# A change to a kernel

A Trainium2 kernel in raw Bass. Each change is traced through the code before it is run; then its result is given, and at the end why.

## The inputs

From the reference program:

~~~python
D_MODEL = 1024
BATCH = 1
SEQ = 512
DEPTH = 1
DEC_BATCH = 8
DEC_SEQ = 16
PAST_LEN = 256
CHUNK = 64
N_META = 16
META_CHUNK = -1
Q_BLOCK = 128
D_CONV = D_MODEL
CONV_W = 3
N_HEADS = 8
D_QK = 64
D_V = 2 * D_QK
D_ATTN = N_HEADS * D_V
PROJ_SIZES = (D_CONV, D_CONV, D_CONV, N_HEADS * 2 * D_QK, N_HEADS * 2 * D_QK, D_ATTN, D_MODEL, D_MODEL)
PROJ_SPLITS = (D_CONV, 2 * D_CONV, 3 * D_CONV, 3 * D_CONV + N_HEADS * 2 * D_QK, 3 * D_CONV + N_HEADS * 4 * D_QK, 3 * D_CONV + N_HEADS * 4 * D_QK + D_ATTN, 3 * D_CONV + N_HEADS * 4 * D_QK + D_ATTN + D_MODEL)
D_PROJ = 3 * D_CONV + N_HEADS * 4 * D_QK + D_ATTN + 2 * D_MODEL
N_GROUPS = 4
EXP_PER_GROUP = 8
N_EXPERTS = N_GROUPS * EXP_PER_GROUP
TOP_K_INNER = 2
D_EXPERT = D_MODEL // 4
ALPHA = (2.0 * DEPTH) ** 0.25
BETA = (8.0 * DEPTH) ** -0.25
LN_EPS = 1e-5
RMS_EPS = 1e-5
kernel_name = 'hybrid_conv_diffattn_hmoe_stream_step'
_drawn_inputs = setup_inputs
def setup_inputs(seed: int = 0) -> dict:
    key = jax.random.key(seed)
    ks = jax.random.split(key, 24)
    nrm = jax.random.normal
    f32 = jnp.float32
    return {
        'x_prompt': nrm(ks[0], (BATCH, SEQ, D_MODEL), f32),
        'x_sample': nrm(ks[1], (DEC_BATCH, DEC_SEQ, D_MODEL), f32),
        'cache_k': nrm(ks[2], (DEPTH, DEC_BATCH, N_META + PAST_LEN, N_HEADS, 2 * D_QK), f32),
        'cache_v': nrm(ks[3], (DEPTH, DEC_BATCH, N_META + PAST_LEN, N_HEADS, D_V), f32),
        'state_conv': nrm(ks[4], (DEPTH, DEC_BATCH, CONV_W - 1, D_CONV), f32),
        'meta_tokens': nrm(ks[5], (N_META, D_MODEL), f32),
        'w_in': nrm(ks[6], (DEPTH, D_MODEL, D_PROJ), f32) * D_MODEL ** -0.5,
        'conv_w': nrm(ks[7], (DEPTH, CONV_W, D_CONV), f32) * CONV_W ** -0.5,
        'lambda_qk': nrm(ks[8], (DEPTH, 4, D_QK), f32) * 0.1,
        'subln_g': 1.0 + 0.02 * nrm(ks[9], (DEPTH, D_V), f32),
        'w_branch': nrm(ks[10], (DEPTH, 2, D_CONV, D_MODEL), f32) * D_CONV ** -0.5,
        'w_out': nrm(ks[11], (DEPTH, D_MODEL, D_MODEL), f32) * (D_MODEL ** -0.5 * BETA),
        'ln1_g': 1.0 + 0.02 * nrm(ks[12], (DEPTH, D_MODEL), f32),
        'ln1_b': 0.02 * nrm(ks[13], (DEPTH, D_MODEL), f32),
        'w_group': nrm(ks[14], (DEPTH, D_MODEL, N_GROUPS), f32) * D_MODEL ** -0.5,
        'b_group': 0.01 * nrm(ks[15], (DEPTH, N_GROUPS), f32),
        'w_router': nrm(ks[16], (DEPTH, D_MODEL, N_EXPERTS), f32) * D_MODEL ** -0.5,
        'b_router': 0.01 * nrm(ks[17], (DEPTH, N_EXPERTS), f32),
        'w_gate_up': nrm(ks[18], (DEPTH, N_EXPERTS, D_MODEL, 2 * D_EXPERT), f32) * D_MODEL ** -0.5,
        'w_down': nrm(ks[19], (DEPTH, N_EXPERTS, D_EXPERT, D_MODEL), f32) * (D_EXPERT ** -0.5 * BETA),
        'ln2_g': 1.0 + 0.02 * nrm(ks[20], (DEPTH, D_MODEL), f32),
        'ln2_b': 0.02 * nrm(ks[21], (DEPTH, D_MODEL), f32),
    }
def setup_inputs(seed=0):
    import zlib
    import numpy as np
    out = dict(_drawn_inputs(seed))
    spreads = {}
    factors = {'subln_g': 6.148, 'b_group': 174.034, 'b_router': 8.0, 'ln2_g': 25.573, 'ln2_b': 23.831}
    for name, (base, spread) in spreads.items():
        noise = np.random.default_rng([zlib.crc32(name.encode()), seed]).standard_normal(out[name].shape)
        drawn = base * np.exp(spread * noise) if base else spread * noise
        out[name] = jnp.asarray(drawn.astype(out[name].dtype))
    for name, factor in factors.items():
        out[name] = (out[name] * factor).astype(out[name].dtype)
    return out
~~~

## The kernel

This version passes the check below. Parts that the changes do not touch are left out, as marked.

~~~python
from contextlib import ExitStack
import concourse.bass as bass
import numpy as np
from concourse import mybir
F32 = mybir.dt.float32
F32R = mybir.dt.float32r
U32 = mybir.dt.uint32
I32 = mybir.dt.int32
ALU = mybir.AluOpType
ACT = mybir.ActivationFunctionType
AX = mybir.AxisListType
P = 128
D = 1024
KT = D // P
META, SEQ, STREAMS, NEW, PAST = 16, 512, 8, 16, 256
SAMPLE = STREAMS * NEW
T = META + SEQ + SAMPLE
TOK = SEQ + SAMPLE
HALF = T // 2
TB = TOK // P
QB = SEQ // P
# ... lines 22 to 32 left out
SPARE = (2 * TOK) // (P + 1)
# ... lines 34 to 37 left out
UNITS = ["h", "cg", "bg", "gc", "ga", "k", "v", "q"]
NU = len(UNITS)
# ... lines 40 to 64 left out
def slab(nc, ctx, name, floats):
    base = (nc.sbuf_base + 31) // 32 * 32
    ctx.enter_context(nc.sbuf_tensor(name, [P, floats], F32))
    return lambda name, shape, dt, at: nc.alloc_sbuf_tensor_at(name, shape, dt, offset=base + 4 * at)
def project_and_attend(nc, d, keep):
    with ExitStack() as ctx:
        sb = lambda name, shape, dt=F32: ctx.enter_context(nc.sbuf_tensor(name, shape, dt))
        pb = lambda name, shape: ctx.enter_context(nc.psum_tensor(name, shape, F32))
        sem = lambda name: ctx.enter_context(nc.semaphore(name))
# ... lines 74 to 77 left out
        hi_place, lo_place = slab(nc, ctx, "hi_slab", 3 * 17 * P), slab(nc, ctx, "lo_slab", 3 * 9 * P + 2 * T + TOK)
        ya_hi, ya_lo = hi_place("ya_hi", [P, KT, TOK], F32R, 0), lo_place("ya_lo", [P, KT, TOK], F32R, 0)
        k_cache, v_cache = hi_place("k_cache", [P, 17, P], F32, 0), hi_place("v_cache", [P, 17, P], F32, 17 * P)
        kcT = hi_place("kcT", [P, 17 * P], F32, 34 * P)
        probT = lo_place("probT", [P, 2, 4 * P], F32, 0)
        at = 3 * 9 * P
        h_buf, u_buf, conv = (lo_place(*x) for x in (("h_buf", [P, T], F32, at), ("u_buf", [P, T], F32, at + T), ("conv", [P, TOK], F32, at + 2 * T)))
        u_hist = sb("u_hist", [P, STREAMS, NEW + 2])
        u_last = sb("u_last", [P, KT, 18])
        hist_T = sb("hist_T", [P, KT, 19])
        taps = hist_T[:, :, 16:19]
        gate = sb("gate", [P, 2, TOK])
        kT, vT, qT = sb("kT", [P, T]), sb("vT", [P, T]), sb("qT", [P, TOK])
        q_maps = sb("q_maps", [P, STREAMS, 32])
        k_rows, v_rows = sb("k_rows", [P, 6, P]), sb("v_rows", [P, 6, P])
        prob = sb("prob", [P, 2, META + SEQ])
        mix = sb("mix", [P, 2, META + SEQ])
        mixT, mixT_meta = keep["w_out_raw"][:].rearrange("p a b -> p (a b)").rearrange("p (t q) -> p t q", t=QB), sb("mixT_meta", [96, SEQ], F32R)
        v_meta, meta_mask = sb("v_meta", [96, P], F32R), sb("meta_mask", [P, 1])
        o_rows, row_scale = sb("o_rows", [P, 2, P]), sb("row_scale", [P, 2])
        neg_max, row_sum = sb("neg_max", [P, 2]), sb("row_sum", [P, 2])
        inv = sb("inv", [P, 4])
        lam = sb("lam", [P, 8])
        lam_in, lam_tmp = sb("lam_in", [P, 256]), sb("lam_tmp", [P, 64])
        x_rows = [buf[:, 8 * n:8 * n + 8, :].rearrange("p a b -> p (a b)") for buf in (k_cache, v_cache) for n in range(2)]
        x_rows.append(kcT[:, 0:D])
        meta_rows = kcT[0:META, D:2 * D]
# ... lines 105 to 111 stand in the diff
        meta_T = [bank_t[0:32, 384:512]] * (QB - 1) + [bank_s[0][0:32, 768:896]]
        bank_r = bank_s[1][:, 640:896]
        bank_n = bank_s[0][:, 640:768]
        ident = const[:, C_ID:C_ID + P]
        names = ["ident_in", "const_in", "meta_in", "state_in", "ones_ready", "lam_in_sem", "lam_sums", "lam_exp",
                 "turned", "turned_hi", "turned_lo", "meta_turned", "meta_hi", "meta_lo", "state_turned", "hist_done", "split_hi", "split_lo", "half_done", "hist_ready",
# ... lines 118 to 124 stand in the diff
        gate_stored = [sem("a_gate_stored0"), sem("a_gate_stored1")]
        gate_in = [sem("a_gate_in0"), sem("a_gate_in1")]
        evicted = [sem("a_evicted0"), sem("a_evicted1")]
        scores = [s["scores0"], s["scores1"]]
        max_ready = [s["max_ready0"], s["max_ready1"]]
        exp_done = [s["exp_done0"], s["exp_done1"]]
        block = ctx.enter_context(nc.Block())
        fill_t = lambda i, n: 10 * i - 8 + n
        fill_o = lambda i, n: 7 * i - 7 + n
        rows_t = lambda i, n: n if isinstance(i, int) and i == 0 else fill_t(i, T_ROWS + n)
        fill_s = lambda i, n: 5 * (i - 1) + n
        T_SAMPLE, T_PROMPT, T_ROWS = 3, 4, 8
        O_TURN, O_ROWS, O_SAMPLE, O_PROMPT, O_NORM = 2, 3, 4, 5, 6
        def turns(eng, body, second_branch):
            body(0, True, False)
            body(1, True, True)
            with eng.Fori(2, HEADS) as i:
                body(i, True, True)
            body(HEADS, False, True)
            second_branch(0, 0, False)
            second_branch(0, 1, False)
            with eng.Fori(1, KT // 2 - 1) as q:
                second_branch(q, 0, False)
                second_branch(q, 1, False)
            second_branch(KT // 2 - 1, 0, False)
            second_branch(KT // 2 - 1, 1, True)
        BRANCH = [NU * HEADS, NU * HEADS + KT]
        one = lambda t, x, cols=slice(0, TOK): t[:, bass.ds(x, 1), cols].rearrange("p a t -> p (a t)")
        def columns(u, half):
            first, w = (0, HALF) if UNITS[u] in ("h", "cg", "k", "v") else (META, TOK // 2)
# ... lines 155 to 158 left out
        def _(sp):
# ... lines 160 to 181 left out
            def body(i, units, attend):
                if not units:
# ... lines 184 to 186 left out
                for u, name in enumerate(UNITS):
                    n = NU * i + u
                    src = w_view[:, :, bass.ds(sp.snap(i * P + COL[name]) if not isinstance(i, int) else i * P + COL[name], P)]
                    wait(sp, s["split_lo"], n - 1)
                    if attend or u > 0:
                        sp.dma_start(w_raw[:, u % 2], src).then_inc(w_in_sem[u % 2], 16)
                    if u == 6:
                        for name, buf, done in (("cache_k", k_cache, "k_cache_in"), ("cache_v", v_cache, "v_cache_in")):
# ... lines 195 to 199 left out
                            else:
                                sp.wait_ge(s["o_full"], fill_o(i, O_ROWS) + 1)
# ... lines 202 to 205 left out
            sp.wait_ge(s["o_full"], fill_o(HEADS, O_PROMPT) + 1)
            for k in range(2):
                sp.dma_start(keep["w_out_raw"][:, k], d["w_out"][0, P * k:P * (k + 1), :]).then_inc(keep["w_out_in"][k], 16)
            sp.wait_ge(s["ya_lo_done"], KT)
# ... lines 210 to 217 left out
        def _(pe):
# ... lines 219 to 235 left out
            def warm(n):
                for _ in range(n):
                    pe.matmul(bank_o[:, 0:P], ones[:], ones[:], start=True, stop=True)
# ... lines 239 to 251 left out
            def unit(i, u, attend):
                n = NU * i + u
                pe.wait_ge(s["split_lo"], n + 1)
                first = u == 0 and not attend
                if u == 0 and attend:
                    pe.wait_ge(s["k_cache_in"], 48 * i)
                for half in range(2):
# ... lines 259 to 266 left out
                    for k in range(KT):
# ... lines 268 to 274 left out
                        if u == 0 and attend and (half, k) in CACHE_AT:
                            turn_cache(i, CACHE_AT[half, k])
            def branch_product(br, m, par):
                n = BRANCH[br] + m
                hi, lo, ready = ((x_hi, x_lo, s["yc_lo_done"]), (ya_hi, ya_lo, s["ya_lo_done"]))[br]
                pe.wait_ge(s["split_lo"], n + 1)
                def part(k, half):
                    cols = slice(TOK // 2 * half, TOK // 2 * (half + 1))
                    out = bank_u[half][:, 0:TOK // 2]
# ... lines 284 to 301 left out
            def turn_cache(i, f):
                if f % 2 == 0:
                    bank, full, free, n = bank_t, "t_full", "t_free", fill_t(i, f // 2)
                else:
                    bank, full, free, n = bank_o, "o_full", "o_free", fill_o(i, f // 2) + 1
# ... lines 307 to 310 left out
            def sample_scores(i):
                pe.wait_ge(s["q_maps_ready"], i)
                pe.wait_ge(s["t_free"], fill_t(i, 3))
                pe.wait_ge(s["o_free"], fill_o(i, 2) + 1)
                for g in range(2):
# ... lines 316 to 320 left out
                    pe.matmul(bank_s[g][:, 3 * P:4 * P], q_all, kT[:, META + SEQ:T], start=True, stop=True).then_inc(scores[g], 1)
            def sample_turn(i):
                pe.wait_ge(s["r_free"], 2 * i)
                for g, bank, full, free, n in ((0, bank_t, "t_full", "t_free", fill_t(i, T_SAMPLE)),
                                               (1, bank_o, "o_full", "o_free", fill_o(i, O_TURN) + 1)):
# ... lines 326 to 330 left out
            def sample_values(i):
                pe.wait_ge(s["v_cache_in"], 48 * i)
                pe.wait_ge(s["t_free"], fill_t(i, T_SAMPLE) + 1)
                pe.wait_ge(s["o_free"], fill_o(i, O_ROWS) + 1)
                for g in range(2):
                    cols = slice(P * g, P * (g + 1))
                    for t in range(OWN):
                        for j in range(4):
                            pe.matmul(bank_o[32 * j:32 * (j + 1), cols], probT[:, g, P * t + 32 * j:P * t + 32 * (j + 1)],
                                      v_cache[:, OWN * (4 * g + j) + t, :], start=(t == 0), stop=False)
                    pe.matmul(bank_o[:, cols], probT[:, g, 2 * P:3 * P], v_cache[:, 16, :], start=False, stop=False)
                    last = pe.matmul(bank_o[:, cols], probT[:, g, 3 * P:4 * P], v_rows[:, 4, :], start=False, stop=True)
                last.then_inc(s["o_full"], 1)
            def sample_merge(i):
                pe.wait_ge(s["o_free"], fill_o(i, O_SAMPLE) + 1)
                for g in range(2):
                    last = pe.matmul(bank_o[:, 0:P], o_rows[:, g, :], const[:, C_SPREAD + P * g:C_SPREAD + P * (g + 1)],
                                     start=(g == 0), stop=(g == 1))
                last.then_inc(s["o_full"], 1)
# ... lines 350 to 356 left out
                        last = pe.matmul(bank_s[m][:, 512:w], qT[r, P * b:P * (b + 1)], kT[r, 512:w], start=True, stop=True)
                    last.then_inc(scores[m], 1)
            def prompt_turn(i, b):
                pe.wait_ge(s["mix_ready"], 4 * (i - 1) + b + 1)
                pe.wait_ge(s["t_free"], fill_t(i, T_PROMPT + b))
                wait(pe, s["mix_meta_lo"], 4 * (i - 1) + b)
                for t in range(b + 1):
                    last = pe.transpose(bank_t[:, P * t:P * (t + 1)], mix[:, b % 2, META + P * t:META + P * (t + 1)], ident)
                pe.transpose(meta_T[b], mix[:, b % 2, 0:32], ident).then_inc(s["t_full"], 1)
            def prompt_values(i):
                pe.wait_ge(s["t_free"], fill_t(i, T_PROMPT + QB - 1) + 1)
                pe.wait_ge(s["mix_meta_copied"], 4 * i)
                pe.wait_ge(s["o_free"], fill_o(i, O_PROMPT) + 1)
                pe.wait_ge(s["v_meta_done"], i)
                pe.matmul(bank_o[:], v_meta[:], mixT_meta[:], start=True, stop=False)
                for t in range(QB):
                    last = pe.matmul(bank_o[:, P * t:SEQ], v_rows[:, t, :], mixT[:, t, P * t:SEQ], start=False, stop=(t == QB - 1))
                last.then_inc(s["o_full"], 1)
            def turn_rows(i, n):
                src, u = ((kT, 5), (vT, 6))[n]
                for half in range(2):
                    pe.wait_ge(evicted[half], NU * i + u + 1)
                wait(pe, s["t_free"], rows_t(i, n))
                for t in range(QB):
                    last = pe.transpose(bank_t[:, P * t:P * (t + 1)], src[:, META + P * t:META + P * (t + 1)], ident)
                last.then_inc(s["t_full"], 1)
# ... lines 383 to 392 stand in the diff
                    pe.wait_ge(evicted[half], NU * HEADS)
                    for k in range(4):
                        last = pe.transpose(bank_u[half][0:18, P * k:P * (k + 1)], u_last[:, 4 * half + k, :], ident)
                last.then_inc(s["last_turned"], 1)
            def body(i, units, attend):
                if not units:
                    turn_last()
                for u in range(NU):
                    if units:
                        unit(i, u, attend)
                    elif 1 <= u < 6:
                        branch_product(0, u, u % 2)
                    if attend:
                        if u == 0:
                            if not units:
                                pe.wait_ge(s["k_cache_in"], 48 * i)
                                for f in range(5):
                                    turn_cache(i, f)
                            sample_scores(i)
                            if not units:
                                pe.wait_ge(s["rows_copied"], 1)
                                branch_product(0, 0, 0)
                        if u == 1:
                            sample_turn(i)
                            prompt_scores(i, 0)
                        if u == 2:
                            sample_values(i)
                        if u == 3:
                            sample_merge(i)
                        if 2 <= u <= 5:
                            prompt_turn(i, u - 2)
                        if 2 <= u <= 4:
                            prompt_scores(i, u - 1)
# ... lines 426 to 432 stand in the diff
                        turn_rows(i, u - 6)
            turns(pe, body, lambda q, par, end: branch_product(1, 2 * q + par, par))
        @block.scalar
        def _(act):
            def split(i, u, pair=None):
                n = NU * i + u if pair is None else 2 * pair + u
                act.wait_ge(w_in_sem[u % 2], 16 * ((NU // 2) * i + u // 2 + 1 if pair is None else pair + 1))
                wait(act, s["half_done"], 2 * (n - 1))
                act.copy(w_hi[:, u % 2], w_raw[:, u % 2]).then_inc(s["split_hi"], 1)
            def take_tile(b):
                act.wait_ge(s["turned"], b + 1)
                act.copy(x_hi[:, :, META + P * b:META + P * (b + 1)], bank_s[b % 2][:].rearrange("p (k c) -> p k c", k=KT)).then_inc(s["turned_hi"], 1)
            def take_meta():
                act.wait_ge(s["meta_turned"], 1)
                act.copy(x_hi[:, :, 0:META], bank_t[:, 0:P].rearrange("p (k c) -> p k c", k=KT)).then_inc(s["meta_hi"], 1)
            for rows, src in ((slice(0, 16), d["state_conv"][0].rearrange("s j d -> (s j) d")), (slice(16, 19), d["conv_w"][0])):
                act.dma_start(state_rows[rows], src).then_inc(s["state_in"], 16)
            act.dma_start(state_rows[19:20, 0:P], d["subln_g"]).then_inc(s["state_in"], 16)
            take_tile(0)
            take_meta()
            take_tile(1)
            split(0, 0)
            take_tile(2)
            act.wait_ge(s["state_turned"], 1)
            act.copy(gain[:, 0:1], bank_u[1][:, 19:20])
            act.copy(hist_T[:], bank_u[1][:, 0:20 * KT].rearrange("p (k c) -> p k c", k=KT)[:, :, 0:19]).then_inc(s["hist_done"], 1)
            take_tile(3)
            take_tile(4)
            def evict_half(i, u, half):
                n = NU * i + u
# ... lines 463 to 467 left out
                if name == "h" and half == 0:
                    for x in range(2):
                        wait(act, evicted[x], NU * (i - 1) + 2)
# ... lines 471 to 485 left out
            def store_gate(i, u):
                name = UNITS[u]
                for half in range(2):
                    act.wait_ge(evicted[half], NU * i + u + 1)
                act.dma_start(d["gates"][int(name == "ga"), bass.ds(i, 1)].rearrange("a p t -> p (a t)"),
                              gate[:, int(name == "ga"), :]).then_inc(gate_stored[name == "ga"], 16)
            def take_cache_last(i, f):
                act.wait_ge(s["o_full"], fill_o(i, f // 2) + 1)
                act.copy(kcT[:, 4 * P * f:4 * P * (f + 1)], bank_o[:]).then_inc(s["o_free"], 1)
# ... lines 495 to 498 left out
            def take_probT(i):
                act.wait_ge(s["o_full"], fill_o(i, O_TURN) + 1)
                act.copy(probT[:, 1, :], bank_o[:]).then_inc(s["o_free"], 1)
# ... lines 502 to 513 left out
            def take_output(i, n, first, w):
                act.wait_ge(s["o_full"], fill_o(i, n) + 1)
                act.copy(ya[:, bass.ds(i - 1, 1), first:first + w].rearrange("p a t -> p (a t)"), bank_o[:, 0:w])
                act.activation(square[:, first:first + w], bank_o[:, 0:w], ACT.Square).then_inc(s["o_free"], 1)
            def take_rows(i, n):
# ... lines 519 to 531 left out
                act.dma_start(out[META:META + SEQ, :].rearrange("(b p) c -> p b c", p=P), rows[:, 0:QB, :]).then_inc(s["kv_stored"], 16)
                out = d["new_" + which + "_sample"][0, :, :, bass.ds(i, 1), :].rearrange("s q a c -> (s q) (a c)")
                act.dma_start(out, rows[:, 4, :]).then_inc(s["kv_stored"], 16)
            def take_roots(i):
                act.wait_ge(s["o_full"], fill_o(i, O_NORM) + 1)
                if not (isinstance(i, int) and i == 1):
                    act.wait_ge(s["normed"], i - 1)
                act.activation(root[:, SEQ:TOK], bank_n, ACT.Sqrt, bias=eps[:, 0:1], scale=1.0 / P)
                act.activation(root[:, 0:SEQ], bank_o[:], ACT.Sqrt, bias=eps[:, 0:1], scale=1.0 / P).then_inc(s["o_free"], 1)
            def store_last():
                act.wait_ge(s["last_turned"], 1)
                act.wait_ge(s["o_full"], fill_o(HEADS - 1, O_PROMPT) + 1)
# ... lines 544 to 550 left out
            def split_conv():
                act.wait_ge(s["half_done"], 2 * NU * HEADS)
                act.wait_ge(evicted[0], NU * HEADS)
                act.wait_ge(evicted[1], NU * HEADS)
                for k in range(KT):
                    act.copy(x_hi[:, k, 0:TOK], yc[:, k]).then_inc(s["yc_hi_done"], 1)
            def split_head(k):
                act.wait_ge(s["normed"], k + 1)
                act.copy(ya_hi[:, k], ya[:, k]).then_inc(s["ya_hi_done"], 1)
            def open_gate(br, m, par):
                act.wait_ge(gate_in[par], 16 * (KT // 2 * br + 1) + (16 * (m // 2) if isinstance(m, int) else 8 * (m - par)))
                act.activation(gate[:, par, :], gate[:, par, :], ACT.Sigmoid).then_inc(s["gate_ready"], 1)
            def body(i, units, attend):
                for u in range(NU):
                    if not units and u == 0:
                        take_cache_last(i, 1)
                    if u + 1 < NU:
# ... lines 568 to 570 left out
                    if units and UNITS[u] not in ("cg", "bg"):
                        for half in range(2):
                            if attend and u == 0:
# ... lines 574 to 578 left out
                    if units and not attend and u == 3:
                        act.wait_ge(s["lam_sums"], 1)
                        act.activation(lam[:, 2:4], lam[:, 0:2], ACT.Exp).then_inc(s["lam_exp"], 1)
                    if not units and u > 0:
                        open_gate(0, u, u % 2)
                    if attend:
                        if u == 0:
                            if not units:
# ... lines 587 to 592 left out
                        if 1 <= u <= 4:
                            if u == 1:
                                take_probT(i)
                            if u == 2 and not units:
                                act.wait_ge(s["last_stored"], 32)
                            if u == 3:
                                take_output(i, O_SAMPLE, SEQ, P)
# ... lines 600 to 604 left out
                        if u == 6:
                            take_output(i, O_PROMPT, 0, SEQ)
                        if u == 7:
                            take_roots(i)
                    if not units:
                        for k in {3: (0,), 4: (1,), 5: (2, 3), 6: (4, 5), 7: (6,)}.get(u, ()):
                            split_head(k)
                    if units and u >= 6:
                        take_rows(i, u - 6)
            def second_branch(q, par, end):
# ... lines 615 to 618 left out
                    split(0, 1 - par, BRANCH[1] // 2 + q + par)
                open_gate(1, m, par)
                if end:
                    for half in range(2):
                        cols = slice(TOK // 2 * half, TOK // 2 * (half + 1))
                        act.wait_ge(s["merged_done"], m + half + 1)
                        act.copy(one(x_hi, m, cols), one(yc, m, cols)).then_inc(s["merged_hi"], 1)
                    return
                act.wait_ge(s["merged_done"], m + 1)
                act.copy(one(x_hi, m), one(yc, m)).then_inc(s["merged_hi"], 1)
            turns(act, body, second_branch)
            act.wait_ge(s["kv_stored"], 96 * HEADS)
        @block.vector
        def _(v):
            def split(i, u, pair=None):
                n = NU * i + u if pair is None else 2 * pair + u
                v.wait_ge(s["split_hi"], n + 1)
                v.tensor_tensor(w_lo[:, u % 2], w_raw[:, u % 2], w_hi[:, u % 2].bitcast(F32), ALU.subtract).then_inc(s["split_lo"], 1)
            def take_tile(b):
                at = slice(META + P * b, META + P * (b + 1))
                v.wait_ge(s["turned_hi"], b + 1)
                v.tensor_tensor(x_lo[:, :, at], bank_s[b % 2][:].rearrange("p (k c) -> p k c", k=KT), x_hi[:, :, at].bitcast(F32),
                                ALU.subtract).then_inc(s["turned_lo"], 1)
            def take_meta():
                v.wait_ge(s["meta_hi"], 1)
                v.tensor_tensor(x_lo[:, :, 0:META], bank_t[:, 0:P].rearrange("p (k c) -> p k c", k=KT), x_hi[:, :, 0:META].bitcast(F32),
                                ALU.subtract).then_inc(s["meta_lo"], 1)
# ... lines 646 to 651 stand in the diff
            take_meta()
            take_tile(1)
            split(0, 0)
            for b in range(2, TB):
                take_tile(b)
            def prepare():
                v.tensor_scalar(gain[:, 1:2], gain[:, 0:1], 1.0 - LAM_INIT, None, ALU.mult)
                v.wait_ge(s["lam_in_sem"], 16)
                for x in range(2):
                    v.tensor_tensor_reduce(lam_tmp[:], lam_in[:, 128 * x:128 * x + 64], lam_in[:, 128 * x + 64:128 * x + 128],
                                           1.0, 0.0, ALU.mult, ALU.add, lam[:, x:x + 1])
                    v.drain()
                v.sem_inc(s["lam_sums"], 1)
                v.wait_ge(s["lam_exp"], 1)
                v.scalar_tensor_tensor(lam[:, 4:5], lam[:, 3:4], -LAM_INIT, lam[:, 2:3], ALU.add, ALU.subtract)
                v.drain()
                v.wait_ge(s["const_in"], 16)
                v.tensor_scalar(lam[:, 6:7], lam[:, 4:5], -1.0, None, ALU.add)
                v.tensor_scalar(meta_mask[:], const[:, C_SIGN:C_SIGN + 1], -1.0, 1.0, ALU.mult, ALU.add)
                v.drain()
                v.tensor_scalar(lam[:, 5:6], lam[:, 6:7], const[:, C_SIGN:C_SIGN + 1], 1.0, ALU.mult, ALU.add)
            def evict_cg(i):
                n = NU * i + 1
                for half in range(2):
                    lo, hi = HALF * half, HALF * (half + 1)
                    v.wait_ge(evicted[half], n)
                    v.wait_ge(s["half_done"], 2 * n + half + 1)
                    v.tensor_tensor(u_buf[:, lo:hi], bank_u[half][:, 0:HALF], h_buf[:, lo:hi], ALU.mult).then_inc(evicted[half], 1)
                v.drain()
                v.tensor_copy(u_hist[:, :, 2:NEW + 2], u_buf[:, META + SEQ:T].rearrange("p (s q) -> p s q", q=NEW))
                v.tensor_copy(u_hist[:, :, 0:2], hist_T[:, bass.ds(i, 1), 0:16].rearrange("p a (s j) -> p (a s) j", j=2))
                v.tensor_copy(u_last[:, bass.ds(i, 1), 0:2].rearrange("p a c -> p (a c)"), u_buf[:, META + SEQ - 2:META + SEQ])
                v.drain()
                v.tensor_copy(u_last[:, bass.ds(i, 1), 2:18].rearrange("p a (s j) -> p (a s) j", j=2), u_hist[:, :, NEW:NEW + 2]).then_inc(s["hist_ready"], 1)
                for t in (2, 1, 0):
                    tap = taps[:, bass.ds(i, 1), t:t + 1].rearrange("p a b -> p (a b)")
                    to = conv[:, SEQ:TOK].rearrange("p (s q) -> p s q", q=NEW)
                    prompt, sample = u_buf[:, META - 2 + t:META - 2 + t + SEQ], u_hist[:, :, t:t + NEW]
                    if t == 2:
                        v.tensor_scalar(conv[:, 0:SEQ], prompt, tap, None, ALU.mult)
                        v.tensor_scalar(to, sample, tap, None, ALU.mult)
                    else:
                        v.scalar_tensor_tensor(conv[:, 0:SEQ], prompt, tap, conv[:, 0:SEQ], ALU.mult, ALU.add)
                        v.scalar_tensor_tensor(to, sample, tap, to, ALU.mult, ALU.add)
                    v.drain()
            def evict_bg(i):
                n = NU * i + 2
                for half in range(2):
                    w = TOK // 2
# ... lines 701 to 708 left out
            def take_cache(i):
                for f in (1, 3):
                    v.wait_ge(s["o_full"], fill_o(i, f // 2) + 1)
                    v.tensor_copy(kcT[:, 4 * P * f:4 * P * (f + 1)], bank_o[:]).then_inc(s["o_free"], 1)
# ... lines 713 to 734 left out
            def take_rows(i):
                v.wait_ge(s["o_full"], fill_o(i, O_ROWS) + 1)
                for g in range(2):
                    last = v.tensor_scalar(o_rows[:, g, :], bank_o[:, P * g:P * (g + 1)], row_scale[:, g:g + 1], None, ALU.mult)
                last.then_inc(s["o_free"], 1)
            def take_v_meta(i):
# ... lines 741 to 743 left out
                    v.tensor_scalar(v_meta[32 * x:32 * (x + 1), :], turned, meta_mask[0:32, :], None, ALU.mult)
                v.drain()
                v.scalar_tensor_tensor(v_meta[64:96, :], turned, meta_mask[0:32, :], v_meta[0:32, :].bitcast(F32),
                                       ALU.mult, ALU.subtract).then_inc(s["v_meta_done"], 1)
            def take_turned(i, b):
                v.wait_ge(s["t_free"], fill_t(i, T_PROMPT + b) + 1)
                cols = slice(P * b, P * (b + 1))
                v.tensor_tensor(mixT_meta[32:64, cols], meta_T[b], mixT_meta[0:32, cols].bitcast(F32),
                                ALU.subtract).then_inc(s["mix_meta_lo"], 1)
                v.tensor_copy(mixT_meta[64:96, cols], mixT_meta[0:32, cols].bitcast(F32)).then_inc(s["mix_meta_copied"], 1)
            def combine_maps(i, b):
                w = keys(b)
                v.wait_ge(exp_done[0], fill_s(i, 1 + b) + 1)
                v.wait_ge(exp_done[1], fill_s(i, 1 + b) + 1)
                v.reciprocal(inv[:, 0:2], row_sum[:])
                v.drain()
                v.tensor_scalar(mix[:, b % 2, 0:w], prob[:, 0, 0:w], inv[:, 0:1], None, ALU.mult)
                v.tensor_scalar(inv[:, 2:3], inv[:, 1:2], lam[:, 4:5], None, ALU.mult)
                v.drain()
                v.scalar_tensor_tensor(mix[:, b % 2, 0:w], prob[:, 1, 0:w], inv[:, 2:3], mix[:, b % 2, 0:w], ALU.mult, ALU.add).then_inc(s["mix_ready"], 1)
            def norm(i):
                v.wait_ge(s["o_free"], fill_o(i, O_NORM) + 2)
                v.reciprocal(root[:], root[:])
                v.drain()
                y = ya[:, bass.ds(i - 1, 1), :].rearrange("p a t -> p (a t)")
                v.scalar_tensor_tensor(y, y, gain[:, 1:2], root[:], ALU.mult, ALU.mult).then_inc(s["normed"], 1)
            def split_conv():
# ... lines 771 to 776 stand in the diff
            def evict_branch(br, m, par):
                n = BRANCH[br] + m
                v.wait_ge(s["gate_ready"], KT * br + m + 1)
                for half in range(2):
                    cols = slice(TOK // 2 * half, TOK // 2 * (half + 1))
                    v.wait_ge(s["half_done"], 2 * n + half + 1)
                    to = one(yc, m, cols) if br == 0 else gated[:, cols]
                    v.tensor_tensor(to, bank_u[half][:, 0:TOK // 2], gate[:, par, cols], ALU.mult).then_inc(evicted[half], 1)
            def norm_and_evict(i):
                n = BRANCH[0] + NU - 1
                v.wait_ge(s["o_free"], fill_o(i, O_NORM) + 2)
                for half in range(2):
                    cols = slice(TOK // 2 * half, TOK // 2 * (half + 1))
                    v.reciprocal(root[:, cols], root[:, cols])
                    v.wait_ge(s["gate_ready"], NU)
                    v.wait_ge(s["half_done"], 2 * n + half + 1)
                    v.tensor_tensor(one(yc, NU - 1, cols), bank_u[half][:, 0:TOK // 2], gate[:, (NU - 1) % 2, cols], ALU.mult).then_inc(evicted[half], 1)
                y = ya[:, HEADS - 1, :]
                v.drain()
                v.scalar_tensor_tensor(y, y, gain[:, 1:2], root[:], ALU.mult, ALU.mult).then_inc(s["normed"], 1)
            def lay_out_q(i):
                for half in range(2):
                    v.wait_ge(evicted[half], NU * i + 8)
                for m in range(2):
                    r = slice(64 * m, 64 * m + 64)
                    q = qT[r, SEQ:TOK].rearrange("p (s q) -> p s q", q=NEW)
                    last = v.tensor_copy(q_maps[r, :, NEW * m:NEW * (m + 1)], q)
                last.then_inc(s["q_maps_ready"], 1)
            def body(i, units, attend):
                for u in range(NU):
                    if not units and u == 0:
                        take_cache_last(i)
                    if u + 1 < NU:
                        split(i, u + 1)
                    else:
                        split(i + 1, 0)
                    if units and UNITS[u] == "cg":
                        if not attend:
                            v.wait_ge(s["hist_done"], 1)
                        evict_cg(i)
                    if units and not attend and u == 3:
# ... lines 818 to 823 stand in the diff
                        evict_branch(0, u, u % 2)
                    if attend:
                        if u == 0:
                            if units:
                                take_cache(i)
                            else:
                                split_conv()
                            maximum(i, 0, 4 * P)
                            if not units:
                                evict_branch(0, 0, 0)
                            scale_rows(i)
                            take_v_meta(i - 1)
                        if u == 1:
                            take_probT(i)
                        if u == 2:
                            take_rows(i)
                        if 2 <= u <= 5:
                            take_turned(i, u - 2)
                        if 1 <= u <= 4:
                            maximum(i, u, keys(u - 1))
                            combine_maps(i, u - 1)
                    if not units:
                        for k in {3: (0,), 4: (1,), 5: (2, 3), 6: (4, 5), 7: (6,)}.get(u, ()):
                            split_head(k)
                    if attend and u == 5 and not (isinstance(i, int) and i == 1):
                        norm(i - 1)
                if units:
                    lay_out_q(i)
            def second_branch(q, par, end):
# ... lines 853 to 857 left out
                if end:
                    v.wait_ge(s["gate_ready"], 2 * KT)
                    for half in range(2):
                        cols = slice(TOK // 2 * half, TOK // 2 * (half + 1))
                        v.wait_ge(s["half_done"], 2 * (BRANCH[1] + m) + half + 1)
                        v.tensor_tensor(gated[:, cols], bank_u[half][:, 0:TOK // 2], gate[:, par, cols], ALU.mult).then_inc(evicted[half], 1)
                        v.drain()
                        v.tensor_tensor(one(yc, m, cols), gated[:, cols], one(yc, m, cols), ALU.add).then_inc(s["merged_done"], 1)
                        v.wait_ge(s["merged_hi"], m + half + 1)
                        v.tensor_tensor(one(x_lo, m, cols), one(yc, m, cols), one(x_hi, m, cols).bitcast(F32), ALU.subtract)
# ... lines 868 to 870 left out
                v.tensor_tensor(one(yc, m), gated, one(yc, m), ALU.add).then_inc(s["merged_done"], 1)
                v.wait_ge(s["merged_hi"], m + 1)
                v.tensor_tensor(one(x_lo, m), one(yc, m), one(x_hi, m).bitcast(F32), ALU.subtract)
            turns(v, body, second_branch)
def route(nc, d, keep):
    with ExitStack() as ctx:
        sb = lambda name, shape, dt=F32: ctx.enter_context(nc.sbuf_tensor(name, shape, dt))
# ... lines 878 to 890 left out
        stats, mv, scratch, eps = sb("stats", [P, 12]), sb("mv", [P, 2]), sb("scratch1", [P, 4]), sb("eps1", [P, 1])
# ... lines 892 to 896 left out
        ones = sb("ones1", [P, P])
# ... lines 898 to 917 left out
        def sync(sp):
# ... lines 919 to 942 left out
            sp.dma_start(d["h_rows"][P * (TB - 1):TOK, :], h[:, TB - 1, :]).then_inc(h_stored[(TB - 1) % 2], 16)
# ... lines 944 to 946 left out
        def tensor(pe):
# ... lines 948 to 980 left out
            def prefix(b):
# ... lines 982 to 985 left out
                pe.matmul(out, ones[:], both[:, b:b + 1, :].to_broadcast((P, TB - b, EXPERTS)),
# ... lines 987 to 1023 left out
        def scalar(act):
# ... lines 1025 to 1031 left out
            for b in range(TB):
# ... lines 1033 to 1038 left out
                act.activation(scratch[:, 0:1], mv[:, 1:2], ACT.Sqrt, bias=eps[:, 0:1], scale=1.0).then_inc(root_done, 1)
# ... lines 1040 to 1057 left out
        def gpsimd(g):
# ... lines 1059 to 1073 left out
            for j in range(2):
                g.indirect_dma_start(out=keep["rows"][:, j, :], out_offset=None, in_=d["h_rows"],
                                     in_offset=bass.IndirectOffsetOnAxis(ap=token[:, j:j + 1], axis=0),
                                     bounds_check=TOK - 1, oob_is_err=False).then_inc(rows_in[j], 16)
        def vector(v):
            for k in range(KT):
                v.wait_ge(split_hi, k + 1)
                v.tensor_tensor(w_lo[:, k], w_raw[k], w_hi[:, k].bitcast(F32), ALU.subtract).then_inc(split_lo, 1)
            v.memset(ones[:], 1.0)
# ... lines 1083 to 1086 left out
            v.memset(eps[:], EPS).then_inc(consts_done, 1)
            v.wait_ge(small_in, SMALL)
            halves = [slice(512 * x, 512 * (x + 1)) for x in range(2)]
            def norm(b):
# ... lines 1091 to 1102 left out
                for cols in halves:
                    v.scalar_tensor_tensor(p[:, cols], p[:, cols], mv[:, 0:1], ln_g[:, cols], ALU.subtract, ALU.mult)
# ... lines 1105 to 1109 left out
            def pick(b):
# ... lines 1111 to 1117 left out
                v.tensor_tensor(shifted[:, b, 0:GROUPS], group8[:, 0:GROUPS], top8[:, 0:1].to_broadcast((P, GROUPS)), ALU.subtract)
# ... lines 1119 to 1128 left out
                v.tensor_tensor(shifted[:, b, 4:5], top8[:, 1:2], top8[:, 0:1], ALU.subtract).then_inc(shifted_ready, 1)
# ... lines 1130 to 1183 left out
            for x in range(3):
                t = slice(2 * x, 2 * x + 2)
                v.wait_ge(keep["up_hi_done"], x + 1)
                v.tensor_tensor(up_lo[:, t, :], keep["up_raw"][0][:, t, :], up_hi[:, t, :].bitcast(F32), ALU.subtract).then_inc(keep["up_lo_done"], 1)
        return {"sync": sync, "tensor": tensor, "scalar": scalar, "gpsimd": gpsimd, "vector": vector}
def run_experts(nc, d, keep):
    with ExitStack() as ctx:
        sb = lambda name, shape, dt=F32: ctx.enter_context(nc.sbuf_tensor(name, shape, dt))
# ... lines 1192 to 1264 left out
        def gpsimd(g):
            def gather(j):
                wait(g, x_turned, 2 * (j - 1))
                g.indirect_dma_start(out=rows[:, j % 2, :], out_offset=None, in_=d["h_rows"],
                                     in_offset=bass.IndirectOffsetOnAxis(ap=token[:, j:j + 1], axis=0),
                                     bounds_check=TOK - 1, oob_is_err=False).then_inc(rows_in[j % 2], 16)
            def scatter(j):
                g.wait_ge(y_taken, j + 1)
                g.indirect_dma_start(out=d["y_choice"], out_offset=bass.IndirectOffsetOnAxis(ap=choice[:, j:j + 1], axis=0),
                                     in_=y_rows[:, j % 2, :], in_offset=None,
                                     bounds_check=2 * TOK - 1, oob_is_err=False).then_inc(y_stored[j % 2], 16)
# ... lines 1276 to 1395 left out
        def vector(v):
            def split_up(j, par, parts=range(4)):
                for x in parts:
                    v.wait_ge(up_hi_done, 4 * j + x + 1)
                    s = slice(2 * x, 2 * x + 2)
                    v.tensor_tensor(up_lo[:, s, :], up_raw[par][:, s, :], up_hi[:, s, :].bitcast(F32), ALU.subtract).then_inc(up_lo_done, 1)
            def take_rows(j, par):
                for half in range(2):
                    v.wait_ge(x_hi_done, 2 * j + half + 1)
                    s = slice(4 * half, 4 * half + 4)
                    v.tensor_tensor(xT_lo[:, par, s, :], bank_x[half][:].rearrange("p (k c) -> p k c", k=4), xT_hi[:, par, s, :].bitcast(F32),
                                    ALU.subtract).then_inc(x_lo_done, 1)
            def body(j, n, par, first, left):
                for x in range(2):
                    v.wait_ge(down_hi_done, 2 * j + x + 1)
                    v.tensor_tensor(down_lo[:, par, x, :], down_raw[par][:, x, :], down_hi[:, par, x, :].bitcast(F32), ALU.subtract).then_inc(down_lo_done, 1)
# ... lines 1412 to 1421 left out
                v.tensor_tensor(aT_lo[:], bank_a[:, 0:2 * P].rearrange("p (k c) -> p k c", k=2), aT_hi[:].bitcast(F32), ALU.subtract).then_inc(a_lo_done, 1)
# ... lines 1423 to 1430 left out
            def lay_out_spare():
# ... lines 1432 to 1442 left out
                v.tensor_tensor(starts, ends, extra, ALU.subtract)
# ... lines 1444 to 1486 left out
def combine(nc, d, keep):
    with ExitStack() as ctx:
        sb = lambda name, shape, dt=F32: ctx.enter_context(nc.sbuf_tensor(name, shape, dt))
# ... lines 1490 to 1493 left out
        stats, mv, scratch, eps = keep["stats2"], keep["mv2"], keep["scratch2"], keep["eps2"]
# ... lines 1495 to 1501 left out
        def sync(sp):
            for b in range(TB):
                for n in range(2):
                    sp.dma_start(picked[:, b, n, :], d["y_choice"][TOK * n + P * b:TOK * n + P * (b + 1), :]).then_inc(picked_in[b][n], 16)
# ... lines 1506 to 1526 left out
        def scalar(act):
            for b in range(TB):
                act.wait_ge(var_ready, b + 1)
                act.activation(scratch[:, b, 0:1], mv[:, b, 1:2], ACT.Sqrt, bias=eps, scale=1.0).then_inc(root_done, 1)
# ... lines 1531 to 1540 left out
        def vector(v):
# ... lines 1542 to 1548 left out
            def center(b):
                y = picked[:, b, 0, :]
                if b < LAST:
                    v.scalar_tensor_tensor(y, bank_y[b % 4], mv[:, b, 0:1], ln_g, ALU.subtract, ALU.mult).then_inc(taken, 1)
                else:
                    for cols in halves:
                        v.scalar_tensor_tensor(y[:, cols], bank_y[b % 4][:, cols], mv[:, b, 0:1], ln_g[:, cols], ALU.subtract, ALU.mult)
# ... lines 1556 to 1568 left out
def program(nc, d):
    with ExitStack() as ctx:
        sb = lambda name, shape, dt=F32: ctx.enter_context(nc.sbuf_tensor(name, shape, dt))
        x_place = slab(nc, ctx, "x_slab", 2 * KT * T)
        x_hi, x_lo = x_place("x_hi", [P, KT, T], F32R, 0), x_place("x_lo", [P, KT, T], F32R, KT * T)
        keep = {"x_hi": x_hi, "x_lo": x_lo, "const": sb("const_sb", [P, C_COLUMN]), "yc": sb("yc", [P, KT, TOK]), "ya": sb("ya", [P, KT, TOK]),
# ... lines 1575 to 1577 left out
        d["gates"] = nc.dram_tensor("gates", [2, KT, P, TOK], F32).ap()
        d["h_rows"] = nc.dram_tensor("h_rows", [TOK, D], F32).ap()
        d["y_choice"] = nc.dram_tensor("y_choice", [2 * TOK, D], F32).ap()
        sem = lambda name: ctx.enter_context(nc.semaphore(name))
# ... lines 1582 to 1588 left out
        keep.update(ln2_g=free[:, 0:D], ln2_b=free[:, D:2 * D], ln2_in=sem("ln2_in"))
        late = free[:, 3 * D:5 * D]
        small = sb("small2", [P, TB * 18 + 1])
        keep.update(diag=late[:, 0:2 * TB * P].rearrange("p (b n c) -> p b n c", b=TB, n=2), diag_alpha=late[:, 2 * TB * P:2 * TB * P + P],
                    diag_ready=sem("diag_ready"), spare_counted=sem("spare_counted"), sem=sem,
                    stats2=small[:, 0:12 * TB].rearrange("p (b x) -> p b x", b=TB), mv2=small[:, 12 * TB:14 * TB].rearrange("p (b x) -> p b x", b=TB),
                    scratch2=small[:, 14 * TB:18 * TB].rearrange("p (b x) -> p b x", b=TB), eps2=small[:, 18 * TB:18 * TB + 1])
        project_and_attend(nc, d, keep)
        banks = ctx.enter_context(nc.psum_tensor("banks", [P, 8 * 512], F32))
        keep["ps"] = lambda x, n=1: banks[:, 512 * x:512 * (x + n)]
        keep["rows_in"] = [sem("rows_in0"), sem("rows_in1")]
        with nc.sbuf_tensor("hot", [P, 2, TB, EXPERTS], F32) as hot, nc.sbuf_tensor("over", [P, TB + 1, EXPERTS], F32) as over, \
                nc.sbuf_tensor("column", [P, P], F32) as column, \
                nc.sbuf_tensor("first_up", [P, KT, 512], F32) as up, nc.sbuf_tensor("first_down", [P, 2, D], F32) as down, \
                nc.sbuf_tensor("w_hi_space", [P, KT * D], F32R) as w_hi, nc.sbuf_tensor("w_lo_space", [P, KT * D], F32R) as w_lo:
# ... lines 1604 to 1612 left out
        block = ctx.enter_context(nc.Block())
# ... lines 1614 to 1635 left out
OUTPUTS = {
    "y_prompt": (1, SEQ, D), "y_sample": (STREAMS, NEW, D),
    "new_k_prompt": (1, 1, META + SEQ, HEADS, P), "new_v_prompt": (1, 1, META + SEQ, HEADS, P), "new_conv_prompt": (1, 1, 2, D),
# ... lines 1639 to 1652 left out
~~~

## The check

Each version is built for the chip and then run in the instruction-level simulator with its race detector on. The run must end, and the outputs must be finite and agree with the reference within bounds. A version can fail by a data race, a semaphore race, a deadlock, NaN or inf, wrong values, a read of memory that it has not written, or a refusal by the build. The simulator fills memory that was never written with NaN and refuses most reads of bytes that still belong to an earlier tile.

## Change 1, to the kernel above

~~~diff
--- before.py
+++ after.py
@@ -105,7 +105,10 @@
         state_rows = mixT[0:20, 0:2, :].rearrange("p a b -> p (a b)")
         last_rows = mixT[0:18, 0:2, :].rearrange("p a b -> p (a b)")
         gated = kT[:, 0:TOK]
-        square, root, ones, eps, gain = sb("square", [P, TOK]), sb("root", [P, TOK]), sb("ones", [P, P]), sb("eps", [P, 1]), sb("gain", [P, 2])
+        square_place = slab(nc, ctx, "square_slab", TOK)
+        square, square_lo = square_place("square", [P, TOK], F32, 0), square_place("square_lo", [P, SEQ], F32R, 0)
+        square_hi, ones_r = sb("square_hi", [P, SEQ], F32R), sb("ones_r", [P, P], F32R)
+        root, ones, eps, gain = sb("root", [P, TOK]), sb("ones", [P, P]), sb("eps", [P, 1]), sb("gain", [P, 2])
         bank_u = [pb("bank_u0", [P, 512]), pb("bank_u1", [P, 512])]
         bank_s = [pb("bank_s0", [P, 1024]), pb("bank_s1", [P, 1024])]
         bank_t, bank_o = pb("bank_t", [P, 512]), pb("bank_o", [P, 512])
@@ -118,7 +121,7 @@
                  "k_cache_in", "v_cache_in", "t_full", "t_free", "o_full", "o_free", "r_full", "r_free",
                  "max_ready0", "max_ready1", "exp_done0", "exp_done1", "scores0", "scores1", "mix_ready",
                  "q_maps_ready", "kv_stored", "last_stored", "last_turned", "rows_copied",
-                 "yc_hi_done", "yc_lo_done", "ya_hi_done", "ya_lo_done", "normed", "gate_ready", "merged_done", "merged_hi", "mix_meta_lo", "mix_meta_copied", "v_meta_done"]
+                 "yc_hi_done", "yc_lo_done", "ya_hi_done", "ya_lo_done", "normed", "gate_ready", "merged_done", "merged_hi", "mix_meta_lo", "mix_meta_copied", "v_meta_done", "square_split"]
         s = {n: sem("a_" + n) for n in names}
         x_in = [sem(f"a_x_in{b}") for b in range(TB)]
         w_in_sem = [sem("a_w_in0"), sem("a_w_in1")]
@@ -383,10 +386,15 @@
                 wait(pe, s["r_free"], 2 * i + n)
                 pe.transpose(bank_r[:, 0:P], src[:, META + SEQ:T], ident)
                 pe.transpose(bank_r[0:32, P:2 * P], src[:, 0:32], ident).then_inc(s["r_full"], 1)
-            def sum_squares(i):
+            def sum_squares(i, units):
                 pe.wait_ge(s["o_free"], fill_o(i, O_NORM) + 1)
                 pe.matmul(bank_n, ones[:], square[:, SEQ:TOK], start=True, stop=True)
-                pe.matmul(bank_o[:], ones[:], square[:, 0:SEQ], start=True, stop=True).then_inc(s["o_full"], 1)
+                if units:
+                    pe.wait_ge(s["square_split"], i)
+                    pe.matmul(bank_o[:], ones_r[:], square_hi[:], start=True, stop=False)
+                    pe.matmul(bank_o[:], ones_r[:], square_lo[:], start=False, stop=True).then_inc(s["o_full"], 1)
+                else:
+                    pe.matmul(bank_o[:], ones[:], square[:, 0:SEQ], start=True, stop=True).then_inc(s["o_full"], 1)
             def turn_last():
                 pe.wait_ge(s["hist_ready"], KT)
                 for half in range(2):
@@ -426,7 +434,7 @@
                         if u == 6:
                             prompt_values(i)
                         if u == 7:
-                            sum_squares(i)
+                            sum_squares(i, units)
                     if not units and u >= 6:
                         branch_product(0, u, u % 2)
                     if units and u >= 6:
@@ -646,6 +654,7 @@
             v.memset(ones[:], 1.0).then_inc(s["ones_ready"], 1)
             v.memset(eps[:], EPS)
             v.memset(q_maps[:], 0.0)
+            v.tensor_copy(ones_r[:], ones[:])
             v.drain()
             v.sem_inc(s["o_free"], 1)
             take_tile(0)
@@ -771,6 +780,11 @@
                 for k in range(KT):
                     v.wait_ge(s["yc_hi_done"], k + 1)
                     v.tensor_tensor(x_lo[:, k, 0:TOK], yc[:, k], x_hi[:, k, 0:TOK].bitcast(F32), ALU.subtract).then_inc(s["yc_lo_done"], 1)
+            def split_square(i):
+                v.wait_ge(s["o_free"], fill_o(i, O_PROMPT) + 2)
+                v.tensor_copy(square_hi[:], square[:, 0:SEQ])
+                v.drain()
+                v.tensor_tensor(square_lo[:], square[:, 0:SEQ], square_hi[:].bitcast(F32), ALU.subtract).then_inc(s["square_split"], 1)
             def split_head(k):
                 v.wait_ge(s["ya_hi_done"], k + 1)
                 v.tensor_tensor(ya_lo[:, k], ya[:, k], ya_hi[:, k].bitcast(F32), ALU.subtract).then_inc(s["ya_lo_done"], 1)
@@ -818,6 +832,8 @@
                         prepare()
                     if units and UNITS[u] == "bg":
                         evict_bg(i)
+                    if units and attend and u == NU - 1:
+                        split_square(i)
                     if not units and u == NU - 1:
                         norm_and_evict(i)
                     elif not units and u > 0:
~~~

### Trace

1. Hunks, in order.
- Allocations: `square` moves into `square_slab` (TOK floats). `square_lo` [P, SEQ] F32R sits at offset 0 of the same slab, over `square[:, 0:SEQ]`. New are `square_hi` [P, SEQ] F32R and `ones_r` [P, P] F32R.
- Names: semaphore `square_split`.
- `sum_squares(i, units)`: with units, a wait on `square_split` and two F32R matmuls into `bank_o`; otherwise the old F32 matmul.
- The call passes `units`.
- Vector prologue: `v.tensor_copy(ones_r[:], ones[:])` between `v.memset(q_maps[:], 0.0)` and `v.drain()`.
- New `split_square(i)`: wait on `o_free`, copy to `square_hi`, drain, subtract into `square_lo`, increment `square_split`.
- Vector body: the call at u = 7 when units and attend.

2. Space. Growth is 2048 bytes for `square_hi` and 512 for `ones_r`, 2560 per partition. Lines 74 to 77, the value of `C_COLUMN` and the allocations of lines 1575 to 1577 are left out, so no total can be formed. The printed buffers do not show an overflow.

3. Alias in the slab. Does `square_lo` destroy data still needed? The subtract reads `square[:, 0:SEQ]` and writes the same addresses element by element, after `square_hi` is complete behind a drain. No later instruction of that head reads `square[:, 0:SEQ]` in the units case: `sum_squares` reads only `square[:, SEQ:TOK]` (bytes 2048 to 2559) and `square_lo` (bytes 0 to 2047). At i = HEADS no split runs, and the F32 matmul reads what `take_output` wrote under `square`. The alias holds.

4. Counts. `fill_o(i, n) = 7i - 7 + n`.
- `split_square(i)` waits `o_free >= fill_o(i, 5) + 2 = 7i`. With the prologue's one increment, 7i means that the prompt fill of head i was released, which `take_output(i, O_PROMPT, 0, SEQ)` does on its Square activation. For i = 1 that is 7, for i = 4 it is 28, for i = 7 it is 49.
- PE waits `o_free >= fill_o(i, 6) + 1 = 7i`, then `square_split >= i`. Calls run for i = 1, 2 to 6 and 7, one increment each, so the value after call i is i. At i = 8 `units` is false on both sides. Counts agree.

5. Can PE and Vector wait on each other? At PE u = 7, `sum_squares` follows `unit(i, 7)`. Vector at u = 7 first runs `split(i + 1, 0)`, needing Scalar's split with `half_done >= 2 * (n - 1)`, n = 8i + 8, so units up to 8i + 6: PE finished those at u = 6. (Scalar's lines 568 to 570 are left out; the u = 7 split there is presumed.) The `o_free` value 7i needs `prompt_values(i)`, at PE u = 6, and Scalar's u = 6 step. Nothing needed comes from behind `sum_squares(i)`, so no cycle appears.

6. Reuse across heads. May Scalar overwrite `square` while PE still reads `square_lo`? `take_roots(i)` waits `o_full >= fill_o(i, O_NORM) + 1`, incremented by the last of the two new matmuls, and it precedes `take_output(i + 1, ...)` on Scalar. Vector's rewrite of `square_hi` waits for `o_free = 7(i + 1)`, released by Scalar after that same wait. Both reuses are ordered.

7. PSUM and operands. The pair into `bank_o` is start then stop with nothing between, 512 columns in one bank. Both operands of each matmul are F32R, as with `v_meta` and `mixT_meta`. Writes to F32R by Vector come from real rounding instructions, and the subtract uses `.bitcast(F32)`. Ones are exact, so hi plus lo keeps the sum's accuracy.

8. Prologue copy. The queue is now
`v.memset(ones[:], 1.0).then_inc(s["ones_ready"], 1)`
`v.memset(eps[:], EPS)`
`v.memset(q_maps[:], 0.0)`
`v.tensor_copy(ones_r[:], ones[:])`
`v.drain()`.
The copy reads the 512 bytes per partition that the first memset writes. What orders the read after that write's completion? Increments of `ones_ready` are not waited on by Vector in the printed lines here. The drain stands after the copy, so it covers `ones_r` for PE but not `ones` for the copy. Only issue order remains.

9. Is issue order enough on this engine? The Trainium skill's VectorE page says the pipeline flush after each Vector operation does not make a same-engine read-after-write safe, and that such an edge is treated as needing a semaphore. It also reports that one intervening Vector operation removed the stale read in measurement, and two memsets stand between here. So the chip would probably deliver ones. That is a timing observation, though, and the check judges ordering, not timing.

10. How does the surrounding code treat the same shape? In `norm_and_evict` the last `v.reciprocal(root[:, cols], ...)` is followed by a `tensor_tensor` into `yc`, and a `v.drain()` still stands before `root` is read. `prepare` drains between the two reductions that reuse `lam_tmp`. `split_square` drains before its own subtract. This is consistent with a detector that takes a drain or a semaphore as the edge and not an intervening instruction. The copy has neither, so write of `ones` and read of `ones` are unordered.

11. `ones_r` towards PE: the copy, then drain, then `v.sem_inc(s["o_free"], 1)`, and PE waits `o_free`. That access is closed.

12. Weighing. The split, counts, alias, reuse and PSUM group all close. The open place is the prologue read of `ones` with no drain or wait after its memset, met on every schedule before any head runs. The forecast is a reported data race on `ones`; the remaining doubt is whether the detector accepts two intervening Vector instructions as ordering.

Verdict before the run: it fails with a data race (chance of passing: 17 in 100).

### Result

The version failed with a data race.

~~~text
RaceCondition: Single-core race (core 0)
READ(ones) without proper synchronization with prior op WRITE(ones) which is DVE instruction #1, but this READ is only synchronized with DVE instructions through #0.
Prior Instruction I-3742 : DVE Memset out=[dt.float32@ones_set:[[128, 128], [1, 128]]] mode=Const constant=1065353216  update:S[a_ones_ready]++1
Current Instruction I-3745 : DVE TensorCopy out=[dt.float32r@ones_r_set:[[128, 128], [1, 128]]] in=[dt.float32@ones_set:[[128, 128], [1, 128]]] 
~~~

## Trying a fix

Step 8 found this: READ(ones) is I-3745, the `tensor_copy` into `ones_r`, and WRITE(ones) is I-3742, the memset that updates `a_ones_ready`, DVE instruction #1. "Only synchronized through #0" means that the two memsets between add no edge. A drain or a wait on `ones_ready` before the copy must supply it.

~~~diff
--- before.py
+++ after.py
@@ -655,4 +655,5 @@
             v.memset(eps[:], EPS)
             v.memset(q_maps[:], 0.0)
+            v.drain()
             v.tensor_copy(ones_r[:], ones[:])
             v.drain()
~~~

The new `v.drain()` orders all three memsets before the copy reads `ones`; the old drain still orders `ones_r` before the `o_free` increment. No count and no space changes. The remaining risk is a second fault in the head loop that this first one hid: the alias of `square_lo` over `square`, the reuse of `square_hi`, or accuracy. Steps 3, 4 and 6 find those ordered, but left-out lines and the space total leave some doubt. Chance of passing: 77 in 100.

The patched version passed the check.

The run confirms that the added `v.drain()` closes the reported pair and that no second fault shows in the simulator; the patched version was not run on a chip. The patch cures the fault and keeps the whole change. The printed lines show no other place to mend.

## Why change 1 failed

The rule: issue order on the Vector engine does not order a read after a write, and instructions in between do not supply the order, as the message shows. A drain supplies it, as the passing run shows, and so does a wait on a semaphore that the write increments, as the page named in step 9 states; that second form was not run here. Before the change, no printed Vector line read `ones`, so the prologue needed no drain between the memsets.

On a chip the harm is unclear: the measurement in step 9 is an observation and not a promised order. This kernel on a chip is not run.

The trace in hindsight. Step 8 found the pair and step 9 the rule. Step 10 inferred from the surrounding code that intervening instructions do not count as order, step 12 kept a doubt about it, and the message settles that they do not. The growth in step 2 recounts as 2048 plus 512, or 2560 bytes, and the count in step 4 as 7i - 7 + 5 + 2 = 7i. Step 5 rested on left-out Scalar lines and said so. The patched version passes with its alias, counts and reuse unchanged, which agrees with steps 3 to 7.

To carry over. When a kernel gains an instruction that reads a tile written earlier on the same Vector queue, in a setup block or elsewhere, check that a drain or a semaphore wait that covers the write stands between the write and the read; a drain after the reader comes too late for that read.
